# A change to a kernel

A Trainium2 kernel in raw Bass. Each change is traced through the code before it is run; then its result is given, and at the end why.

## The inputs

From the reference program:

~~~python
D_MODEL = 1024
BATCH = 1
SEQ = 512
DEPTH = 1
GRID_W = 64
CTX_LEN = 256
N_BRANCH = 4
MIX_WIDTH = D_MODEL // N_BRANCH
POOL_WINDOWS = (2, 4, 8, 16)
POOL_GROUPS = len(POOL_WINDOWS)
FNET_GROUPS = 4
HYENA_ORDER = 2
HYENA_BANDS = 16
HYENA_POS_DIM = 1 + 2 * HYENA_BANDS
HYENA_FILTER_HIDDEN = 64
HYENA_DECAY_TARGET = 1e-2
HYENA_FAST_DECAY = 0.3
HYENA_SLOW_DECAY = 1.5
HYENA_DECAY_SHIFT = 0.05
SHORT_CONV = 3
NA_HEAD_DIM = 64
NA_HEADS = MIX_WIDTH // NA_HEAD_DIM
NA_WIN_H = 8
NA_WIN_W = 16
FFN_HIDDEN = 2816
EPS = 1e-6
NEG_INF = -1e30
POOL_OFF = 0
FNET_OFF = POOL_OFF + MIX_WIDTH
HYENA_OFF = FNET_OFF + MIX_WIDTH
NA_OFF = HYENA_OFF + 3 * MIX_WIDTH
GATE_OFF = NA_OFF + 3 * MIX_WIDTH
IN_WIDTH = GATE_OFF + N_BRANCH * D_MODEL
N_MIXERS = 2
N_META = 16
FOX_HEADS = 16
FOX_HEAD_DIM = D_MODEL // FOX_HEADS
FOX_Q_BLOCK = 128
HGRN_EXPAND = 128
HGRN_HEADS = D_MODEL // HGRN_EXPAND
HGRN_DK = HGRN_EXPAND
HGRN_DV = D_MODEL // HGRN_HEADS
HGRN_CHUNK = 64
def setup_inputs(seed=0):
    out = dict(first_inputs(seed))
    for name, value in second_inputs(seed + 1).items():
        if name != "x":
            out[name + "_2"] = value
    return out
def setup_inputs(seed=0):
    import zlib
    import numpy as np
    out = dict(_drawn_inputs(seed))
    spreads = {}
    factors = {'ctx': 3.453,
     'b_mod': 4.329,
     'norm1_g': 8.0,
     'norm2_g': 7.646,
     'pool_scale': 8.0,
     'hyena_conv_b': 8.0,
     'hyena_filt_w1': 5.405,
     'hyena_filt_b1': 8.0,
     'hyena_filt_w2': 5.805,
     'hyena_filt_b2': 8.0,
     'hyena_filt_w3': 5.415,
     'hyena_filt_b3': 8.0,
     'hyena_freq': 8.0,
     'na_rpb': 8.0,
     'ffn_conv_b': 8.0,
     'attn_norm_2': 8.0,
     'ffn_norm_2': 3.906,
     'final_norm_2': 2.888,
     'fox_q_norm_2': 8.0,
     'fox_k_norm_2': 8.0}
    for name, (base, spread) in spreads.items():
        noise = np.random.default_rng([zlib.crc32(name.encode()), seed]).standard_normal(out[name].shape)
        drawn = base * np.exp(spread * noise) if base else spread * noise
        out[name] = jnp.asarray(drawn.astype(out[name].dtype))
    for name, factor in factors.items():
        out[name] = (out[name] * factor).astype(out[name].dtype)
    return out
~~~

## The kernel

This version passes the check below. Parts that the changes do not touch are left out, as marked.

~~~python
import math
import numpy as np
import concourse.bass as bass
from concourse import mybir
from concourse.alu_op_type import AluOpType as ALU
F32 = mybir.dt.float32
F32R = mybir.dt.float32r
ACT = mybir.ActivationFunctionType
AX = mybir.AxisListType
L = 512
NT = 528
D = 1024
EPS = 1e-6
PHASES = []
NPE = [0]
TWO_PI = 2.0 * math.pi
C1 = 6.28125
C2 = 0.0019350051879882812
C3 = TWO_PI - C1 - C2
MAGIC = 12582912.0
VEC = [("b_mod", 48), ("norm1_g", 8), ("norm2_g", 8), ("pool_scale", 2), ("conv_w", 18), ("conv_b", 6),
       ("skip", 4), ("fconv_w", 66), ("fconv_b", 22), ("final_g", 8), ("attn_g", 8), ("ffn_g", 8),
       ("final2_g", 8), ("cc", 16), ("q_g", 1), ("k_g", 1), ("f_b1", 1), ("f_b2", 1), ("f_freq", 1),
       ("fox_b", 1)]
VOFF = {}
NV = 0
# ... lines 27 to 30 left out
    def __init__(self, fn, waits, sem, amount):
        self.fn, self.waits, self.sem, self.amount = fn, waits, sem, amount
        self.used = False
        self.value = 0
class Queue:
    def __init__(self, sem):
        self.sem, self.items, self.last = sem, [], None
    def put(self, fn, after=(), chain=True, sem=None, amount=1):
        waits = [t for t in after if t is not None]
        if chain and self.last is not None:
            waits.append(self.last)
        for t in waits:
            t.used = True
        tok = Tok(fn, waits, sem or self.sem, amount)
        self.items.append(tok)
        self.last = tok
        return tok
    def count(self, totals):
        for t in self.items:
            if t.used or t.amount == 16:
                totals[id(t.sem)] = totals.get(id(t.sem), 0) + t.amount
                t.value = totals[id(t.sem)]
# ... lines 53 to 65 left out
def build(nc, A, out):
    U8 = 1024
    base = (nc.sbuf_base + 31) // 32 * 32
    def sbt(name, shape, dt, off):
        return nc.alloc_sbuf_tensor_at(name, shape, dt, offset=base + off)
    PS = nc.alloc_psum_tensor("PS", [128, 4096], F32)
    def bank(b, n=512, p0=0, p1=128, off=0):
        return PS[p0:p1, b * 512 + off:b * 512 + off + n]
    def sem(name):
        return nc.alloc_semaphore(name)
    PE, V, S, G, SP = (Queue(sem(n)) for n in ("s_pe", "s_dve", "s_act", "s_pool", "s_sp"))
    def mm(o, l, r, start, stop, after=()):
        NPE[0] += 2 if l.dtype == F32 else 1
        return PE.put(lambda e: e.matmul(o, l, r, start=start, stop=stop), after, chain=False)
    def tr(o, i, ident, after=()):
        NPE[0] += 1
        return PE.put(lambda e: e.transpose(o, i, ident), after, chain=False)
    def act(o, i, f, after=(), bias=None, scale=1.0, accum=None):
        kw = {} if bias is None else {"bias": bias}
        if accum is not None:
            kw["accum_out"] = accum
        return S.put(lambda e: e.activation(o, i, f, scale=scale, **kw), after)
    def tt(o, a, b, op, after=(), q=None):
        return (q or V).put(lambda e: e.tensor_tensor(o, a, b, op), after)
    def ts(o, a, s1, s2, op0, op1=None, after=(), q=None):
        if op1 is None:
            return (q or V).put(lambda e: e.tensor_scalar(o, a, s1, None, op0), after)
        return (q or V).put(lambda e: e.tensor_scalar(o, a, s1, s2, op0, op1), after)
    def stt(o, a, s, b, op0, op1, after=()):
        return V.put(lambda e: e.scalar_tensor_tensor(o, a, s, b, op0, op1), after)
    def cp(o, a, after=(), q=None):
        return (q or V).put(lambda e: e.tensor_copy(o, a), after)
    def rcp(o, a, after=()):
        return V.put(lambda e: e.reciprocal(o, a), after)
    def rmax(o, a, after=(), negate=False):
        return V.put(lambda e: e.tensor_reduce(o, a, AX.X, ALU.max, negate=negate), after)
    def memset(q, o, v, after=()):
        return q.put(lambda e: e.memset(o, v), after)
    nload = [0]
    def load(dst, src, after=(), q=None):
        nload[0] += 1
        s = sem(f"ld{nload[0]}")
        return (q or SP).put(lambda e: e.dma_start(dst, src), after, chain=False, sem=s, amount=16)
    VT = sbt("VT", [128, NV], F32, 0)
    ID = sbt("ID", [128, 128], F32, 1024 + 128)
    ONE = sbt("ONE", [128, 128], F32, 1664)
    MASK = sbt("MASK", [128, 128], F32, 2176)
    MODT = sbt("MODT", [128, 96], F32, 2688)
    SM = sbt("SM", [128, 256], F32, 3072)
    CACT = sbt("CACT", [128, 16], F32, 4096)
    CTMP = sbt("CTMP", [128, 16], F32, 4160)
    RST = sbt("RST", [128, 528], F32, 4224)
    FIX = 6400
    assert NV * 4 <= 1152
    WS = sbt("WS", [128, 3, 2048], F32, FIX)
    WH = sbt("WH", [128, 2, 2048], F32R, FIX + 24 * U8)
    WL = sbt("WL", [128, 2, 2048], F32R, FIX + 40 * U8)
    XO = FIX + 56 * U8
    XH = sbt("XH", [128, 8, NT], F32R, XO)
    XL = sbt("XL", [128, 8, NT], F32R, XO + 16896)
    SQ = sbt("SQ", [128, 8, NT], F32, XO + 16896)
    ZO = XO + 33792
    HH = sbt("HH", [128, 22, L], F32R, ZO)
    HL = sbt("HL", [128, 22, L], F32R, ZO + 45056)
    X = sbt("X", [128, 8, L], F32, ZO + 90112)
    TO = ZO + 90112 + 16384
    T = [sbt(f"T{i}", [128, L], F32, TO + 2048 * i) for i in range(3)]
    assert base + TO + 3 * 2048 <= nc.sbuf_usable_end, (base + TO + 6144, nc.sbuf_usable_end)
    def vec(name, i=0, p0=0, p1=128):
        c = VOFF[name] + i
        return VT[p0:p1, c:c + 1]
# ... lines 137 to 152 left out
    def cols(w, c, n, raw=False, k0=0, k1=8):
        chunks.append((raw, k1 - k0, n, [(0, w[:, k0:k1, c:c + n])]))
# ... lines 155 to 184 left out
    class Stream:
        def __init__(self):
            self.at = -1
            self.loaded = 0
            self.split = 0
            self.landed = {}
            self.left = {}
            self.conv = {}
            self.nconv = 0
            self.done = {}
            self.place = {}
            self.hold = False
            self.at_done = False
        def resume(self):
            self.hold = False
            self.done[self.nconv - 1] = self.done[self.nconv - 2] = PE.last
            self.at_done = True
# ... lines 202 to 231 left out
        def next(self):
            if self.at >= 0:
                if self.at_done:
                    self.at_done = False
                elif self.at in self.conv:
                    self.done[self.conv[self.at][2]] = PE.last
                elif self.at not in self.left:
                    self.left[self.at] = [PE.last]
            self.at += 1
            j = self.at
            self.loads()
            self.convert(j)
            if j + 1 in self.landed and not self.hold:
                self.convert(j + 1)
            self.loads()
            raw, nk, n, parts = chunks[j]
            if raw:
                v = WS[:, j % 3, 0:nk * n].rearrange("p (k n) -> p k n", k=nk)
                return v, None, self.landed[j]
            s = self.place[j]
            vh = WH[:, s, 0:nk * n].rearrange("p (k n) -> p k n", k=nk)
            vl = WL[:, s, 0:nk * n].rearrange("p (k n) -> p k n", k=nk)
            return vh, vl, [self.conv[j][0], self.conv[j][1]]
    W = Stream()
    free = {b: [] for b in range(8)}
    t_rst = [None]
    ring = [0]
    def take(b):
        r = free[b]
        free[b] = []
        return r
    def nextbank(banks=(0, 1, 2)):
        ring[0] += 1
        return banks[ring[0] % len(banks)]
    def prod(o, terms, after=(), first=True, last=True):
        n = len(terms)
        for i, (lh, ll, rh, rl) in enumerate(terms):
            t = mm(o, lh, rh, first and i == 0, False, after if i == 0 else ())
            t = mm(o, lh, rl, False, False)
            t = mm(o, ll, rh, False, last and i == n - 1)
        return t
    def prod32(o, terms, after=()):
        n = len(terms)
        for i, (l, r) in enumerate(terms):
            t = mm(o, l, r, i == 0, i == n - 1, after if i == 0 else ())
        return t
    def split(hi, lo, full, after=()):
        h = act(hi, full, ACT.Copy, after=after)
        l = tt(lo, full, hi.bitcast(F32), ALU.subtract, after=[h, *after])
        return [h, l]
    class Stats:
        def __init__(self, n, tiles=T):
            self.tiles = tiles
            self.n, self.k, self.free = n, 0, [None, None]
            self.blocks = [(x, min(128, n - x)) for x in range(0, n, 128)]
            self.started = False
        def to_banks(self, tile, t, last):
            fr = [] if self.started else [b for i in range(len(self.blocks)) for b in take(3 + i)]
            for i, (x, w) in enumerate(self.blocks):
                u = mm(bank(3 + i, 1, p1=w), tile[:, x:x + w], ONE[:, 0:1], not self.started, last,
                       [t, t_one, *fr] if i == 0 else ())
            self.started = True
            return u
        def add(self, src, after, direct=False):
            k, n, acc = self.k, self.n, self.tiles[2]
            self.k += 1
            if k == 0:
                self.acc = act(acc[:, 0:n], src, ACT.Square, after=[*after, *t_t, V.last])
                return
            sq = self.tiles[k % 2][:, 0:n]
            s = act(sq, src, ACT.Square, after=[*after, *t_t, self.free[k % 2], *([V.last] if k < 3 else [])])
            if direct:
                self.free[k % 2] = self.to_banks(sq, s, False)
            else:
                self.acc = self.free[k % 2] = tt(acc[:, 0:n], acc[:, 0:n], sq, ALU.add, after=[s, self.acc])
        def end(self, stat):
            blocks = self.blocks
            nb, w = len(blocks), blocks[0][1]
# ... lines 310 to 323 left out
    t_t = []
    def rms_stats(after, src, n, stat, direct=()):
        st = Stats(n)
        for k in range(8):
            st.add(src(k), after[k], k in direct)
        return st.end(stat)
    def rms_apply(st, src, n, c0, scales, shifts, dst, sq, ready=(), full=False):
        b, t = st
        rinv = b if isinstance(b, bass.AP) else bank(b, n)
# ... lines 333 to 357 left out
    def prodk(outs, terms_of, after, ready_k):
        for k in range(8):
            for x, o in enumerate(outs):
                lh, ll, rh, rl = terms_of[x][k]
                w = [*after, *ready_k[k]] if x == 0 else ()
                mm(o, lh, rh, k == 0, False, w)
                mm(o, lh, rl, False, False)
                t = mm(o, ll, rh, False, k == 7)
        return t
# ... lines 367 to 369 left out
    MROW = [sbt(f"MROW{i}", [2, 256], F32, ZO + (110 + i) * U8) for i in range(2)]
    def mark(name):
        PHASES.append((name, NPE[0]))
# ... lines 373 to 375 left out
    CA = CACT[:, :].rearrange("p (j k) -> p j k", j=2)
    MT = MODT[:, :].rearrange("p (m j) -> p m j", j=2)
    MODB = 7
    t_mod = {}
    def modchunk(i):
        w, _, ready = W.next()
        b = MODB - i % 2
        fr = take(b)
# ... lines 384 to 388 left out
        def rest():
            for m in range(2):
                t = mm(bank(b, 2, off=256 + 2 * m), mrow[:, 128 * m:128 * m + 128], ID[0:2, 0:2], True, True,
                       [row, t_id])
            t_mrow[i % 2] = [t]
            for m in range(2):
                mb = 2 * i + m
                v = ts(MODT[:, 2 * mb:2 * mb + 2], bank(b, 2, off=256 + 2 * m), vec("b_mod", mb), None, ALU.add,
                       after=[t, t_vec])
                t_mod[mb] = v
            free[b] = [v]
        return rest
    MACC = sbt("MACC", [128, 256], F32, ZO + 111 * U8)
    MSRC = sbt("MSRC", [128, 2, 4, 256], F32, ZO + 64 * U8)
    l_ms = [None, None]
    def mload(i, h, after):
        src = A["w_mod"][512 * h:512 * h + 512, 256 * i:256 * i + 256].rearrange("(k p) n -> p k n", p=128)
        l_ms[h] = load(MSRC[:, h, :, :], src, [after], G)
# ... lines 407 to 416 left out
        def rest():
            fr = take(MODB)
            for m in range(2):
                t = mm(bank(MODB, 1, off=m), MACC[:, 128 * m:128 * m + 128], ONE[:, 0:1], True, True, [v, *fr])
            t_macc[:] = [t]
            o = MODT[:, 4 * i:4 * i + 4].rearrange("p (m j) -> p m j", j=2)[:, :, 0]
            u = tt(o, bank(MODB, 2), VT[:, 2 * i:2 * i + 2], ALU.add, after=[t])
            free[MODB] = [u]
            t_mod[2 * i] = t_mod[2 * i + 1] = u
        return rest
    mark("hyena filters")
    def zone(name, shape, dt, k):
        return sbt(name, shape, dt, ZO + int(k * U8))
    KR = zone("KR", [128, 4, L], F32, 0)
    KI = zone("KI", [128, 4, L], F32, 8)
    FC = zone("FC", [128, 4, 1024], F32, 16)
    FH = zone("FH", [128, 4, 2, L], F32, 32)
    FP = zone("FP", [128, 4, L], F32, 48)
    FM = zone("FM", [128, 4, L], F32, 56)
    FD = zone("FD", [128, 4, 256], F32, 64)
    FW3 = zone("FW3", [65, 1024], F32, 68)
    FT = zone("FT", [33, L], F32, 72)
    FW1 = zone("FW1", [33, 64], F32, 74)
    FW2 = zone("FW2", [64, 64], F32, 74.25)
    FA = zone("FA", [64, L], F32, 75)
    FK = zone("FK", [64, L], F32, 77)
    FS1 = zone("FS1", [65, L], F32, 79)
    FAB = zone("FAB", [128, 2, L], F32, 81)
    FN = zone("FN", [128, 2, 256], F32, 85)
# ... lines 446 to 455 left out
    def sine(o, pre, bname, after, busy=()):
        a = ts(FA[:, :], pre, vec(bname, 0, 0, 64), vec("f_freq", 0, 0, 64), ALU.add, ALU.mult,
               after=[*after, *busy, t_vec])
        ts(FK[:, :], FA[:, :], 1.0 / TWO_PI, MAGIC, ALU.mult, ALU.add)
        ts(FK[:, :], FK[:, :], -MAGIC, None, ALU.add)
        for c in (C1, C2, C3):
            stt(FA[:, :], FK[:, :], -c, FA[:, :], ALU.mult, ALU.add)
        c = ts(FA[:, :], FA[:, :], 3.1415925, -3.1415925, ALU.min, ALU.max)
        s = act(o, FA[:, :], ACT.Sin, after=[c])
        return a, s
# ... lines 466 to 473 left out
    free[3] = free[4] = [s2]
# ... lines 475 to 478 left out
    ST = SM[:, 240:252]
# ... lines 480 to 516 left out
        free[absb[o]] = [c]
    mark("modulation of the first norm")
    CTX = zone("CTX", [128, 8, 256], F32, 16)
# ... lines 520 to 524 left out
    def scal(col):
        return lambda k: SM[:, col + k:col + k + 1]
    def vecs(name):
        return lambda k: vec(name, k)
    def modcol(part, j=0):
        return lambda k: MT[:, 8 * part + k, j:j + 1]
    def xdst(c0, n):
        return lambda k: (XH[:, k, c0:c0 + n], XL[:, k, c0:c0 + n])
    xn = rms_apply(xst, xk, L, 0, scal(A1), modcol(0), xdst(0, L), SQ, [t_a1])
    FNF = FN[:, :, :].rearrange("p o c -> p (o c)")
    for j in range(4):
        for kind, (src, dst) in enumerate(((FP, KR), (FM, KI))):
# ... lines 537 to 544 left out
    HCH = zone("HCH", [128, 8, 256], F32R, 24)
    HCL = zone("HCL", [128, 8, 256], F32R, 32)
    SQC = zone("SQC", [128, 8, 256], F32, 72)
    def terms(w, wl, c, n=128, tok=(0, L), XX=(XH, XL), nk=8, k0=0):
        return [(w[:, k, c:c + n], wl[:, k, c:c + n], XX[0][:, k0 + k, tok[0]:tok[1]],
                 XX[1][:, k0 + k, tok[0]:tok[1]]) for k in range(nk)]
    def terms_t(w, wl, tok, XX=(XH, XL)):
        return [(XX[0][:, k, tok[0]:tok[1]], XX[1][:, k, tok[0]:tok[1]], w[:, k, :], wl[:, k, :])
                for k in range(8)]
    def flat(x):
        return [t for y in x for t in y]
    mark("projections")
    YH = zone("YH", [128, 8, L], F32R, 72)
    YL = zone("YL", [128, 8, L], F32R, 88)
    PU = zone("PU", [128, 2, NT], F32, 47.75)
    FU = zone("FU", [128, 2, L], F32, 43.75)
    HV = zone("HV", [128, 6, L], F32, 52)
    Q1 = zone("Q1", [128, 2, L], F32, 64)
    K1 = zone("K1", [128, 2, L], F32, 68)
    V1 = zone("V1", [128, 4, 256], F32, 20)
    KC = zone("KC", [128, 2, 256], F32, 16)
    VC = zone("VC", [128, 2, 256], F32, 18)
    m1 = memset(G, PU[:, :, 0:8], 0.0, [t_filter, t_fpe])
    m2 = memset(G, PU[:, :, 520:528], 0.0)
    def conv3(dst, src, w, bias, after):
        a = act(dst, src, ACT.Identity, after=after, bias=bias, scale=w[1])
        stt(dst[:, 1:L], src[:, 0:L - 1], w[0], dst[:, 1:L], ALU.mult, ALU.add, [a])
        return stt(dst[:, 0:L - 1], src[:, 1:L], w[2], dst[:, 0:L - 1], ALU.mult, ALU.add)
    CLS = zone("CLS", [128, 4, 1024], F32, 88)
    CC = zone("CC", [128, 256], F32, 110.25)
    AB = zone("AB", [128, 4, 2, 256], F32, 80)
    l_cls = load(CLS[:, :, :], A["four_l"].rearrange("(k p) n -> p k n", p=128), [*flat(xn), V.last, S.last], G)
    l_cc = load(CC[:, :], A["four_c"], [*flat(xn), V.last, S.last], G)
    CNT = zone("CNT", [128, 2, L], F32, 72)
    PW = zone("PW", [128, 2, 128], F32, 111.25)
# ... lines 580 to 583 left out
    PR = zone("PR", [128, 2, L], F32, 106.125)
    def windows(part):
        if part == 0:
            for m in range(2):
                tt(P2[:, m, 1:528], PU[:, m, 0:527], PU[:, m, 1:528], ALU.add,
                   [pj["pool", 0], pj["pool", 1], m2, *flat(cn), PE.last])
            for m in range(2):
                tt(P4[:, m, 2:527], P2[:, m, 1:526], P2[:, m, 3:528], ALU.add)
            return tt(P8[:, 4:525], P4[:, 1, 2:523], P4[:, 1, 6:527], ALU.add)
        tt(PR[64:128, 1, :], P8[64:128, 4:516], P8[64:128, 12:524], ALU.add)
        cp(PR[0:64, 0, :], P2[0:64, 0, 8:520])
        cp(PR[64:128, 0, :], P4[64:128, 0, 8:520])
        cp(PR[0:64, 1, :], P8[0:64, 8:520])
        tt(CNT[:, :, :], PR[:, :, :], CNT[:, :, :], ALU.mult, [l_cnt])
        return tt(CNT[:, :, :], CNT[:, :, :], PU[:, :, 8:520], ALU.subtract)
    pj = {}
    for i in range(8):
        w, wl, ready = W.next()
        if i < 7:
            if i == 0:
                bb = [nextbank(), nextbank()]
                tf = prodk([bank(b) for b in bb], [terms(w, wl, 128 * m) for m in range(2)],
                           [*ready, *take(bb[0]), *take(bb[1])], xn)
            for m in range(2):
                if i == 0:
                    b, t = bb[m], tf
                else:
                    b = nextbank()
                    t = prod(bank(b), terms(w, wl, 128 * m), [*ready, *flat(xn), *take(b)])
                if i == 0:
                    pj["pool", m] = v = cp(PU[:, m, 8:520], bank(b), [t, m2])
                elif i == 1:
                    pj["fnet", m] = v = act(FU[:, m, :], bank(b), ACT.Copy, [t])
                elif i < 5:
                    c = 2 * (i - 2) + m
                    pj["hy", c] = v = conv3(HV[:, c, :], bank(b), [vec("conv_w", 6 * x + c) for x in range(3)],
                                            vec("conv_b", c), [t, t_fpe])
                elif i == 5:
                    pj["q", m] = v = act(Q1[:, m, :], bank(b), ACT.Copy, [t], scale=0.125)
                else:
                    pj["k", m] = v = act(K1[:, m, :], bank(b), ACT.Copy, [t])
                free[b] = [v]
            if i == 6:
                for m in range(2):
                    b = nextbank()
                    t = prod(bank(b, 256), terms(w, wl, 128 * m, tok=(0, 256), XX=(HCH, HCL)),
                             [*ready, *flat(cn), *take(b)])
                    pj["kc", m] = v = act(KC[:, m, :], bank(b, 256), ACT.Copy, [t])
                    free[b] = [v]
        else:
            for c in range(4):
                b = nextbank()
                t = prod(bank(b, 256), terms_t(w, wl, (128 * c, 128 * c + 128)), [*ready, *take(b)])
                pj["v", c] = v = act(V1[:, c, :], bank(b, 256), ACT.Copy, [t])
                free[b] = [v]
            for c in range(2):
                b = nextbank()
                t = prod(bank(b, 256), terms_t(w, wl, (128 * c, 128 * c + 128), XX=(HCH, HCL)), [*take(b)])
                pj["vc", c] = v = act(VC[:, c, :], bank(b, 256), ACT.Copy, [t])
                free[b] = [v]
        if i == 0:
# ... lines 645 to 647 left out
        if i == 2:
            cn = rms_apply(cstat.end(ST), lambda k: CTX[:, k, :], 256, 0, scal(AC), modcol(0, 1),
                           lambda k: (HCH[:, k, :], HCL[:, k, :]), SQC, [t_a1, t_fpe])
            l_cnt = load(CNT[:, :, :], A["inv_cnt"], flat(cn), G)
        if i in (5, 6):
            t_win = windows(i - 5)
    t_pe_proj = PE.last
    DM = zone("DM", [128, 4, 1024], F32, 24)
    l_dm = load(DM[:, :, :], A["dct4"].rearrange("(k p) n -> p k n", p=128), [t_pe_proj], G)
    def half(m):
        return 64 * (m % 2), 64 * (m % 2) + 64
    mark("fourier mixer")
    ab = {}
    for tb in range(4):
        b = nextbank()
        fr = take(b)
        for fb in range(2):
            t = mm(bank(b, 256, off=256 * fb), FU[:, fb, 128 * tb:128 * tb + 128], CC[:, :], True, True,
                   [l_cc, pj["fnet", 0], pj["fnet", 1], *fr])
        ab[tb] = v = cp(AB[:, tb, :, :].rearrange("p f n -> p (f n)"), bank(b), [t, pj["fnet", 1]])
        free[b] = [v]
    ysplit = {}
    for fb in range(2):
        b = nextbank()
        t = prod32(bank(b), [(AB[:, tb, fb, 128 * x:128 * x + 128], CLS[:, tb, 512 * x:512 * x + 512])
                             for tb in range(4) for x in range(2)], [l_cls, ab[3], *take(b)])
        v = cp(T[0][:, :], bank(b), [t])
        free[b] = [v]
        ysplit["f", fb] = [T, v, t]
        if fb == 0:
            a0 = v
            cpx = cp(T[1][:, :], T[0][:, :], [v])
        else:
            t_fn = t
    split(YH[:, 2, :], YL[:, 2, :], T[1][:, :], [cpx, t_fn])
    t_fs = split(YH[:, 3, :], YL[:, 3, :], T[0][:, :], [v, t_fn])
    mark("pooling mixer")
    for m in range(2):
        b = nextbank()
        t = mm(bank(b), PW[:, m, :], CNT[:, m, :], True, True, [t_win, l_pw, *take(b)])
        c = act(T[m][:, :], bank(b), ACT.Copy, [t, *t_fs], scale=vec("pool_scale", m))
        free[b] = [c]
        t_ps = split(YH[:, m, :], YL[:, m, :], T[m][:, :], [c, t_fn])
    mark("hyena mixer")
    ZT = zone("ZT", [128, 4, 256], F32, 43.75)
    ZS = zone("ZS", [128, 4, L], F32, 80)
    YP = zone("YP", [128, 4, L], F32, 96)
# ... lines 695 to 697 left out
    for n in range(2):
# ... lines 699 to 708 left out
        for j in range(4):
# ... lines 710 to 717 left out
            zc, zs = ZS[:, j, 0:256], ZS[:, j, 256:512]
            kc, ks = KR[:, j, 256 * n:256 * n + 256], KI[:, j, 256 * n:256 * n + 256]
            tp = T[2][:, 0:256]
            tt(YP[:, j, 0:256], zc, kc, ALU.mult, [a])
            tt(tp, zs, ks, ALU.mult)
            tt(YP[:, j, 0:256], YP[:, j, 0:256], tp, ALU.subtract)
            tt(YP[:, j, 256:512], zc, ks, ALU.mult)
            tt(tp, zs, kc, ALU.mult)
            t_yp = tt(YP[:, j, 256:512], YP[:, j, 256:512], tp, ALU.add)
        for cb in range(2):
            b = nextbank((5, 6))
            t = prod32(bank(b), [(YP[:, j, 256 * x + 128 * cb:256 * x + 128 * cb + 128],
                                  DM[:, j, 512 * x:512 * x + 512]) for j in range(4) for x in range(2)],
                       [t_yp, *take(b)])
            v = stt(Z1[:, cb, :] if n == 0 else T[cb][:, :], zsrc[:, cb, :], vec("skip", 2 * n + cb), bank(b),
                    ALU.mult, ALU.add, [t, t_ps[0]])
# ... lines 734 to 739 left out
        zsrc = Z1[:, :, :]
    t_hpe = t
    for cb in range(2):
        t_hs = split(YH[:, 4 + cb, :], YL[:, 4 + cb, :], T[cb][:, :], [v, t_hpe])
    mark("neighbourhood attention")
    TR = zone("TR", [64, 60, 64], F32, 0)
    BM = zone("BM", [128, 4, 896], F32, 24)
    BAND = zone("BAND", [128, 64], F32, 38)
    JJ = zone("JJ", [64, 2, 128], F32, 38.5)
    NTP = [zone(f"NTP{i}", [128, 768], F32, 52 + 3 * i) for i in range(3)]
    NPT = [zone(f"NPT{i}", [128, 6, 128], F32, 40 + 3 * i) for i in range(2)]
    AT = zone("AT", [128, 4, 4], F32, 49)
    l_tr = load(TR[:, :, :], A["rpb_rows"], [t_yp], G)
    l_bd = load(BAND[:, :], A["band"], [t_hpe], G)
    l_jj = load(JJ[:, :, :], A["flip"], [t_hpe], G)
    t_bm = None
    for h in range(4):
        for c in range(2):
            b = nextbank()
            s0 = 1 + 7 * c
            fr = take(b)
            for x in range(2):
                t = mm(bank(b, 448), JJ[:, x, :],
                       TR[:, 15 * h + s0 - x:15 * h + s0 - x + 7, :].rearrange("p a k -> p (a k)"),
                       x == 0, x == 1, [l_tr, l_jj, *fr])
            t_bm = tt(BM[:, h, 448 * c:448 * c + 448].rearrange("p (s k) -> p s k", k=64),
                      bank(b, 448).rearrange("p (s k) -> p s k", k=64),
                      BAND[:, :].unsqueeze(1).broadcast_to([128, 7, 64]), ALU.add, [t, l_bd])
            free[b] = [t_bm]
    def attention(units, scores, soften, chunks_of, pt, values, finish):
        done = {}
        def part_c(n):
            values(n, done[n])
            finish(n)
        sc = {0: scores(0)}
        pr = {0: soften(0, sc[0])}
        for n in range(units):
            if n + 1 < units:
                sc[n + 1] = scores(n + 1)
            done[n] = pt(n, pr[n])
            if n >= 1:
                part_c(n - 1)
            if n + 1 < units:
                pr[n + 1] = soften(n + 1, sc[n + 1])
        part_c(units - 1)
    def softmax(tile, w, stat, extra, after):
        m = rmax(stat[:, 0:1], tile[:, 0:w], after, negate=True)
        e = act(tile[:, 0:w], tile[:, 0:w], ACT.Exp, [m], bias=stat[:, 0:1], accum=stat[:, 1:2])
        rcp(stat[:, 2:3], stat[:, 1:2], [e])
        return ts(tile[:, 0:w], tile[:, 0:w], stat[:, 2:3], None, ALU.mult)
    pe_tr = {}
    pv_last = {}
    def na_scores(n):
        h, i = n // 4, n % 4
        b = (0, 4)[n % 2]
        a0, a1 = half(h)
        q = Q1[a0:a1, h // 2, 128 * i:128 * i + 128]
        fr = [*take(b), *take(b + 1), pj["q", h // 2], pj["k", h // 2], pj["kc", h // 2]]
        mm(bank(b), q, K1[a0:a1, h // 2, :], True, True, fr)
        return mm(bank(b + 1, 256), q, KC[a0:a1, h // 2, :], True, True)
    def na_soften(n, t):
        h, i = n // 4, n % 4
        b = (0, 4)[n % 2]
        tile = NTP[n % 3]
        old = pe_tr.get(n - 3)
        s0 = 64 * (6 - 2 * i)
        v = tt(tile[:, 0:512], bank(b), BM[:, h, s0:s0 + 512], ALU.add, [t, t_bm, old, t_hs[0]])
        c = cp(tile[:, 512:768], bank(b + 1, 256))
        free[b] = [c]
        free[b + 1] = [c]
        return softmax(tile, 768, AT[:, n % 4, :], None, [])
    def na_pt(n, p):
        fr = [*take(2), *take(3), p]
        for c in range(6):
            t = tr(PS[:, 1024 + 128 * c:1152 + 128 * c], NTP[n % 3][:, 128 * c:128 * c + 128], ID[:, :], fr)
        pe_tr[n] = t
        s = act(NPT[n % 2][:, :, :].rearrange("p c q -> p (c q)"), PS[:, 1024:1792], ACT.Copy,
                [t, pv_last.get(n - 2)])
        free[2] = free[3] = [s]
        return s
    def na_values(n, ready):
        h, i = n // 4, n % 4
        a0, a1 = half(h)
        b = 6 + h // 2
        fr = [ready, *take(b), *[pj["v", c] for c in range(4)], pj["vc", 1]]
        for c in range(6):
            v = V1[:, c, 64 * h:64 * h + 64] if c < 4 else VC[:, c - 4, 64 * h:64 * h + 64]
            t = mm(PS[a0:a1, 512 * b + 128 * i:512 * b + 128 * i + 128], v, NPT[n % 2][:, c, :], c == 0, c == 5,
                   fr if c == 0 else ())
        pv_last[n] = t
    def na_finish(n):
        if n % 8 != 7:
            return
        m = n // 8
        c = act(T[m][:, :], bank(6 + m), ACT.Copy, [pv_last[n], *t_hs])
        free[6 + m] = [c]
        split(YH[:, 6 + m, :], YL[:, 6 + m, :], T[m][:, :], [c])
    attention(16, na_scores, na_soften, None, na_pt, na_values, na_finish)
    t_y = [S.last, V.last]
    t_na_pe = PE.last
    mark("gates and branches")
    GT = [zone("GT0", [128, 8, L], F32, 0), zone("GT1", [128, 8, L], F32, 48)]
    MGH = zone("MGH", [128, 8, L], F32R, 16)
    MGL = zone("MGL", [128, 8, L], F32R, 32)
    gt_free = [[t_na_pe, *t_y], [t_na_pe, *t_y]]
    mg = []
    later = []
    for h in range(2):
        mload(8, h, t_na_pe)
    META = sbt("META", [128, 8, 16], F32, ZO + 110 * U8 + 256)
    l_meta = load(META[:, :, :], A["metaT"].rearrange("(k p) n -> p k n", p=128), [t_na_pe], G)
    allb = (0, 1, 2)
    for dd in range(4):
        g = GT[dd % 2]
        tg = {}
        for b4 in range(4):
            w, wl, ready = W.next()
            for m in range(2):
# ... lines 858 to 861 left out
                if later:
                    later.pop()()
            later.append(modchunk_v(8 + 4 * dd + b4))
        w, wl, ready = W.next()
        for m in range(2):
# ... lines 867 to 883 left out
    MSQ = [sbt(f"MSQ{i}", [128, 16], F32, ZO + 112 * U8 + 64 * i) for i in range(3)]
    MRMS = sbt("MRMS", [128, 16], F32, ZO + 112 * U8 + 192)
# ... lines 886 to 890 left out
    st = Stats(L)
    for i in range(4):
        w, wl, ready = W.next()
# ... lines 894 to 940 left out
        st = Stats(L)
# ... lines 942 to 963 left out
    def meta_apply():
        meta.extend(rms_apply((MRMS[:, :], t_mrms), mk, 16, 0, vecs("attn_g"), None, xdst(0, 16), SQ, [t_upe]))
    st = ffn_down(hid, modcol(5), meta_apply)
# ... lines 967 to 970 left out
    QT = zone("QT", [128, 8, L], F32, 0)
    KT = zone("KT", [128, 8, NT], F32, 16)
    VH = zone("VH", [128, 5, 1024], F32R, 32.5)
    VL = zone("VL", [128, 5, 1024], F32R, 52.5)
    FG = [zone(f"FG{m}", [128, L], F32, 72.5 + 2 * m) for m in range(7)] + [T[0]]
    SQQ = [zone(f"SQQ{i}", [128, NT], F32, 33 + 2.25 * i) for i in range(2)]
    SQH = zone("SQH", [128, 2, NT], F32R, 37.5)
    SQL = zone("SQL", [128, 2, NT], F32R, 42)
    E2 = zone("E2", [16, 8, 128], F32, 72.5)
    E2R = zone("E2R", [16, 8, 128], F32R, 72.5)
    KQ = zone("KQ", [16, NT], F32, 76.5)
    KQH = zone("KQH", [16, NT], F32R, 78.75)
    KQL = zone("KQL", [16, NT], F32R, 81)
    E16 = zone("E16", [128, 8, 16], F32, 83.25)
    E16R = zone("E16R", [128, 8, 16], F32R, 83.25)
    CT = sbt("CT", [16, NT], F32, TO + 2048)
    CQ = sbt("CQ", [128, 4, 16], F32, TO + 4224)
    BT = sbt("BT", [128, 4, 4], F32, TO + 4480)
# ... lines 989 to 994 left out
    def headsum(m, src, n, t, pieces):
        s = act(SQQ[m % 2][:, 0:n], src, ACT.Square, [t, sq_free[m % 2]])
        h = act(SQH[:, m % 2, 0:n], SQQ[m % 2][:, 0:n], ACT.Copy, [t_dn])
        l = tt(SQL[:, m % 2, 0:n], SQQ[m % 2][:, 0:n], SQH[:, m % 2, 0:n].bitcast(F32), ALU.subtract,
               [h, sq_free[m % 2], t_dn])
        def products(fr):
            for o, a, e in pieces:
                mm(o, E16R[:, m, :], SQH[:, m % 2, a:e], m == 0, False, [l, t_e16, *fr])
                tq = mm(o, E16R[:, m, :], SQL[:, m % 2, a:e], False, m == 7)
            sq_free[m % 2] = tq
            return tq
        return s, products
    t_kq = [None]
    def headrms(sums, last, n):
        s = act(KQ[:, 0:n], sums, ACT.Sqrt, [last, t_eps], bias=SM[0:16, 255:256], scale=1.0 / 64)
        r = rcp(KQ[:, 0:n], KQ[:, 0:n], [s])
        h = act(KQH[:, 0:n], KQ[:, 0:n], ACT.Copy, [r, t_kq[0]])
        return s, tt(KQL[:, 0:n], KQ[:, 0:n], KQH[:, 0:n].bitcast(F32), ALU.subtract, [h])
# ... lines 1013 to 1035 left out
        w, wl, ready = W.next()
# ... lines 1037 to 1056 left out
        w, wl, ready = W.next()
# ... lines 1058 to 1079 left out
        w, wl, ready = W.next()
# ... lines 1081 to 1094 left out
    FB = sbt("FB", [16, NT], F32, TO + 6144)
    FE = zone("FE", [16, NT], F32, 82)
    FO = zone("FO", [16, NT], F32, 84.25)
    w, wl, ready = W.next()
    fr = [*take(4), *take(5)]
# ... lines 1100 to 1103 left out
    free[4] = free[5] = [v]
# ... lines 1105 to 1108 left out
    v = memset(V, FO[:, :], 1.0, [t])
    v = V.put(lambda e: e.tensor_tensor_scan(CT[:, :], FO[:, :], FB[:, :], 0.0, ALU.mult, ALU.add))
    t_scan = v
    tgt = []
    for i in range(4):
        if i == 3:
            W.hold = True
        w, wl, ready = W.next()
        for m in range(2):
# ... lines 1118 to 1120 left out
            free[b] = [s]
            tgt.append(s)
        if i == 1:
            fr = take(0)
            for x in range(4):
                t = tr(bank(0, 16, off=16 * x), CT[:, 16 + 128 * x:144 + 128 * x], ID[0:16, 0:16], [t_scan, *fr])
            t_cq = cp(CQ[:, :, :].rearrange("p i h -> p (i h)"), bank(0, 64), [t])
            free[0] = [t_cq]
            t_ct = ts(CT[:, :], CT[:, :], -1.0, None, ALU.mult)
    t_last_proj = PE.last
    def room(name, shape, dt, k):
        return sbt(name, shape, dt, XO + int(k * U8))
    KS = [room(f"KS{i}", [128, NT], F32R, 2.0625 * i) for i in range(2)]
    NM = [room(f"NM{i}", [128, 1344], F32, 8.25 + 5.25 * i) for i in range(2)]
    NCK = [room(f"NCK{i}", [128, NT], F32, (18.75, 29)[i]) for i in range(2)]
    FTP = [room(f"FTP{i}", [128, NT], F32, 20.8125 + 2.0625 * i) for i in range(3)]
    FTP.append(sbt("FTP3", [128, NT], F32, TO + 6144))
    TF = room("TF", [128, L], F32, 27)
    WO = (FIX + 24 * U8, FIX + 40 * U8)
    PT = [[sbt(f"PT{g}{j}", [128, 1920], F32R, WO[j] + 6656 * g) for j in range(2)] for g in range(2)]
    PM = [room(f"PM{j}", [16, L], F32R, 4.125 + 2 * j) for j in range(2)]
    QS = [sbt(f"QS{i}", [128, L], F32R, WO[i] + 14 * U8) for i in range(2)]
    QO = zone("QO", [128, 8, L], F32R, 0)
    KO = zone("KO", [128, 8, NT], F32R, 16)
    mark("fox attn")
    units = [(h, i) for h in range(16) for i in range(4)]
    U0 = [0, 144, 416, 816]
    l_nck, t_nm, t_score, t_ttr, t_exp, t_p, t_tr, t_pt, t_pv, conv = {}, {}, {}, {}, {}, {}, {}, {}, {}, {}
    t_xo = []
    t_pm = {}
    def fx_bias(h):
        src = CT[h:h + 1, :].unsqueeze(1).broadcast_to([1, 128, NT])
        l_nck[h] = l = load(NCK[h % 2][:, :], src, [t_ct, t_last_proj, t_nm.get(4 * h - 5)])
        for i in range(4):
            w = 144 + 128 * i
            o = NM[h % 2]
            g = ts(o[:, U0[i]:U0[i] + w], NCK[h % 2][:, 0:w], CQ[:, i, h:h + 1], None, ALU.add,
                   after=[l, t_cq, t_ttr.get(4 * (h - 2) + i), t_last_proj], q=G)
            d = o[:, U0[i] + w - 128:U0[i] + w]
            t_nm[4 * h + i] = tt(d, d, MASK[:, :], ALU.add, [t_mask], q=G)
    def fx_split(m, x):
        src, n = (KT[:, m, :], NT) if x else (QT[:, m, :], L)
        hi, lo = (KS if x else QS)[m % 2], (KO if x else QO)[:, m, :]
        conv[m, x] = split(hi[:, 0:n], lo, src, [t_last_proj, tqn, tkn, t_score.get(8 * (m - 2) + 7)])
    def fx_scores(n):
        h, i = units[n]
        a0, a1 = half(h)
        m = h // 2
        b = n % 2
        w = 144 + 128 * i
        off = 248 if i == 3 else 0
        pieces = [(0, 264), (264, 528)] if i == 3 else [(0, w)]
        fr = [*take(b), *(take(2) if i == 3 else ()), *conv[m, 0], *conv[m, 1]]
        ql, qh = QO[a0:a1, m, 128 * i:128 * i + 128], QS[m % 2][a0:a1, 128 * i:128 * i + 128]
# ... lines 1175 to 1180 left out
    def fx_max(n):
        h, i = units[n]
        w = 144 + 128 * i
        o = 512 * (n % 2) + (248 if i == 3 else 0)
        src, nm, tile = PS[:, o:o + w], NM[h % 2][:, U0[i]:U0[i] + w], FTP[n % 4]
        acc = BT[:, n % 4, 0:1]
        t_ttr[n] = v = V.put(lambda e: e.tensor_tensor_reduce(tile[:, 0:w], src, nm, -1.0, 3.0e38, ALU.add, ALU.min,
                                                             acc), [t_score[n], t_nm[n], t_tr.get(n - 4)])
        free[n % 2] = [v]
        if i == 3:
            free[2] = [v]
    def fx_exp(n):
        w = 144 + 128 * units[n][1]
        tile = FTP[n % 4]
        t_exp[n] = act(tile[:, 0:w], tile[:, 0:w], ACT.Exp, [t_ttr[n]], bias=BT[:, n % 4, 0:1], scale=-1.0,
                       accum=BT[:, n % 4, 1:2])
    def fx_rcp(n):
        t_p[n] = rcp(BT[:, n % 4, 2:3], BT[:, n % 4, 1:2], [t_exp[n]])
    def fx_scale(n):
        w = 144 + 128 * units[n][1]
        tile = FTP[n % 4]
        t_p[n] = act(tile[:, 0:w], tile[:, 0:w], ACT.Copy, [t_p[n]], scale=BT[:, n % 4, 2:3])
    def fx_tr(n):
        h, i = units[n]
        tile = FTP[n % 4]
        fr = [*take(3 + n % 2), *(take(5) if i == 0 else ()), t_p[n]]
        for c in range(i + 1):
            t = tr(bank(3 + n % 2, 128, off=128 * c), tile[:, 16 + 128 * c:144 + 128 * c], ID[:, :], fr)
        t_tr[n] = tr(bank(5, 128, p1=16, off=128 * i), tile[:, 0:16], ID[:, :], fr)
    def fx_parts(n, j):
        h, i = units[n]
        out = [(PT[h % 2][j][:, 128 * i:128 * i + 384 * (i + 1)].rearrange("p (c s) -> p c s", s=384)[:, :, 0:128],
                bank(3 + n % 2, 128 * (i + 1)).rearrange("p (c q) -> p c q", q=128), t_pv.get(h - 2))]
        if i == 3:
            out.append((PM[j][:, :], bank(5, p1=16), t_pm.get(h - 1)))
        return out
    def fx_hi(n):
        for o, src, old in fx_parts(n, 0):
            t_pt[n] = act(o, src, ACT.Copy, [t_tr[n], old])
    def fx_lo(n):
        for (o, src, old), (hi, _, _) in zip(fx_parts(n, 1), fx_parts(n, 0)):
            v = tt(o, src, hi.bitcast(F32), ALU.subtract, [t_pt[n], old])
            if o.shape[0] == 128:
                free[3 + n % 2] = [v]
        if units[n][1] == 3:
            free[5] = [v]
        t_pt[n] = v
    def fx_values(h, c):
        m = h // 2
        a0, a1 = half(h)
# ... lines 1231 to 1234 left out
        vh, vl = (z[0:p, c, 128 * m:128 * m + 128] for z in (VH, VL))
        ph, pl = ((PM[j][:, :] if c == 4 else PT[h % 2][j][:, 4 * q0:3 * q0 + 512]) for j in range(2))
# ... lines 1237 to 1245 left out
        free[b] = [v]
# ... lines 1247 to 1282 left out
    st = Stats(L)
    for i in range(4):
        w, wl, ready = W.next()
# ... lines 1286 to 1305 left out
    st = ffn_down(hid, None)
# ... lines 1307 to 1320 left out
        def _(e):
            PE.emit(e)
        @block.vector
        def _(e):
            V.emit(e)
        @block.scalar
        def _(e):
            S.emit(e)
        @block.gpsimd
        def _(e):
            G.emit(e)
        @block.sync
        def _(e):
            SP.emit(e)
            for s, v in end:
                e.wait_ge(s, v)
def constants():
# ... lines 1338 to 1358 left out
    tt = np.arange(L)
    inv = np.zeros((128, 2, L))
    for g, win in enumerate((2, 4, 8, 16)):
        lo = np.clip(tt - win // 2, 0, L)
        hi = np.clip(tt - win // 2 + win, 0, L)
# ... lines 1364 to 1367 left out
    band = np.tile(np.where(ok, 0.0, -1e30), (2, 1))
# ... lines 1369 to 1383 left out
def pack(x):
    A = {}
    vecs = np.zeros((128, NV), np.float32)
    def put(name, a):
        vecs[:a.shape[0], VOFF[name]:VOFF[name] + a.shape[1]] = a
    def cols(a):
        return a.reshape(-1, 128).T
# ... lines 1391 to 1436 left out
def kernel(**inputs):
# ... lines 1438 to 1444 left out
    for name, a in arrays.items():
        a = np.ascontiguousarray(a)
        feed[f"in_{name}"] = a
        aps[name] = nc.dram_tensor(f"in_{name}", a.shape, _mybir.dt.from_np(a.dtype), kind="ExternalInput").ap()
    out = nc.dram_tensor("out_0", (D, L), _mybir.dt.float32, kind="ExternalOutput").ap()
# ... lines 1450 to 1453 left out
~~~

## The check

Each version is built for the chip and then run in the instruction-level simulator with its race detector on. The run must end, and the outputs must be finite and agree with the reference within bounds. A version can fail by a data race, a semaphore race, a deadlock, NaN or inf, wrong values, a read of memory that it has not written, or a refusal by the build. The simulator fills memory that was never written with NaN and refuses most reads of bytes that still belong to an earlier tile.

## Change 1, to the kernel above

~~~diff
--- before.py
+++ after.py
@@ -598,6 +598,8 @@
         return tt(CNT[:, :, :], CNT[:, :, :], PU[:, :, 8:520], ALU.subtract)
     pj = {}
     for i in range(8):
+        if i == 7:
+            W.hold = True
         w, wl, ready = W.next()
         if i < 7:
             if i == 0:
@@ -656,6 +658,14 @@
     l_dm = load(DM[:, :, :], A["dct4"].rearrange("(k p) n -> p k n", p=128), [t_pe_proj], G)
     def half(m):
         return 64 * (m % 2), 64 * (m % 2) + 64
+    WO = (FIX + 24 * U8, FIX + 40 * U8)
+    Q1H = sbt("Q1H", [128, 2, L], F32R, WO[0] + 12 * U8)
+    K1H = sbt("K1H", [128, 2, L], F32R, WO[1] + 12 * U8)
+    Q1L = zone("Q1L", [128, 2, L], F32R, 64)
+    K1L = zone("K1L", [128, 2, L], F32R, 68)
+    KCL = zone("KCL", [128, 2, 256], F32R, 16)
+    qks = split(Q1H[:, :, :], Q1L[:, :, :], Q1[:, :, :], [pj["q", 0], pj["q", 1], t_pe_proj])
+    qks += split(K1H[:, :, :], K1L[:, :, :], K1[:, :, :], [pj["k", 0], pj["k", 1], t_pe_proj])
     mark("fourier mixer")
     ab = {}
     for tb in range(4):
@@ -746,9 +756,6 @@
     BM = zone("BM", [128, 4, 896], F32, 24)
     BAND = zone("BAND", [128, 64], F32, 38)
     JJ = zone("JJ", [64, 2, 128], F32, 38.5)
-    NTP = [zone(f"NTP{i}", [128, 768], F32, 52 + 3 * i) for i in range(3)]
-    NPT = [zone(f"NPT{i}", [128, 6, 128], F32, 40 + 3 * i) for i in range(2)]
-    AT = zone("AT", [128, 4, 4], F32, 49)
     l_tr = load(TR[:, :, :], A["rpb_rows"], [t_yp], G)
     l_bd = load(BAND[:, :], A["band"], [t_hpe], G)
     l_jj = load(JJ[:, :, :], A["flip"], [t_hpe], G)
@@ -766,75 +773,106 @@
                       bank(b, 448).rearrange("p (s k) -> p s k", k=64),
                       BAND[:, :].unsqueeze(1).broadcast_to([128, 7, 64]), ALU.add, [t, l_bd])
             free[b] = [t_bm]
-    def attention(units, scores, soften, chunks_of, pt, values, finish):
-        done = {}
-        def part_c(n):
-            values(n, done[n])
-            finish(n)
-        sc = {0: scores(0)}
-        pr = {0: soften(0, sc[0])}
-        for n in range(units):
-            if n + 1 < units:
-                sc[n + 1] = scores(n + 1)
-            done[n] = pt(n, pr[n])
-            if n >= 1:
-                part_c(n - 1)
-            if n + 1 < units:
-                pr[n + 1] = soften(n + 1, sc[n + 1])
-        part_c(units - 1)
-    def softmax(tile, w, stat, extra, after):
-        m = rmax(stat[:, 0:1], tile[:, 0:w], after, negate=True)
-        e = act(tile[:, 0:w], tile[:, 0:w], ACT.Exp, [m], bias=stat[:, 0:1], accum=stat[:, 1:2])
-        rcp(stat[:, 2:3], stat[:, 1:2], [e])
-        return ts(tile[:, 0:w], tile[:, 0:w], stat[:, 2:3], None, ALU.mult)
-    pe_tr = {}
-    pv_last = {}
+    KCH = zone("KCH", [128, 2, 256], F32R, 40)
+    VHN = zone("VHN", [128, 6, 256], F32R, 42)
+    VLN = zone("VLN", [128, 6, 256], F32R, 48)
+    NTP = [zone(f"NTP{i}", [128, 768], F32, 52 + 3 * i) for i in range(4)]
+    AT = zone("AT", [128, 4, 8], F32, 39.5)
+    NPT = [[sbt(f"NPT{g}{j}", [128, 6, 2, 128], F32R, WO[j] + 6 * U8 * g) for j in range(2)] for g in range(2)]
+    kcs = split(KCH[:, :, :], KCL[:, :, :], KC[:, :, :], [pj["kc", 0], pj["kc", 1], t_hpe])
+    split(VHN[:, 0:4, :], VLN[:, 0:4, :], V1[:, :, :], [*[pj["v", c] for c in range(4)], t_hpe, t_yp])
+    vs = split(VHN[:, 4:6, :], VLN[:, 4:6, :], VC[:, :, :], [pj["vc", 0], pj["vc", 1]])
+    n_score, n_ttr, n_exp, n_p, n_tr, n_pt, n_pv = {}, {}, {}, {}, {}, {}, {}
     def na_scores(n):
         h, i = n // 4, n % 4
-        b = (0, 4)[n % 2]
+        m, b, b2 = h // 2, n % 2, (2, 5)[n % 2]
         a0, a1 = half(h)
-        q = Q1[a0:a1, h // 2, 128 * i:128 * i + 128]
-        fr = [*take(b), *take(b + 1), pj["q", h // 2], pj["k", h // 2], pj["kc", h // 2]]
-        mm(bank(b), q, K1[a0:a1, h // 2, :], True, True, fr)
-        return mm(bank(b + 1, 256), q, KC[a0:a1, h // 2, :], True, True)
-    def na_soften(n, t):
+        qh, ql = (x[a0:a1, m, 128 * i:128 * i + 128] for x in (Q1H, Q1L))
+        fr = [*take(b), *take(b2), *qks, *kcs]
+        for o, kh, kl in ((bank(b), K1H[a0:a1, m, :], K1L[a0:a1, m, :]),
+                          (bank(b2, 256), KCH[a0:a1, m, :], KCL[a0:a1, m, :])):
+            mm(o, qh, kh, True, False, fr)
+            mm(o, qh, kl, False, False)
+            t = mm(o, ql, kh, False, True)
+        n_score[n] = t
+    def na_max(n):
         h, i = n // 4, n % 4
-        b = (0, 4)[n % 2]
-        tile = NTP[n % 3]
-        old = pe_tr.get(n - 3)
+        tile, st = NTP[n % 4], AT[:, n % 4, :]
         s0 = 64 * (6 - 2 * i)
-        v = tt(tile[:, 0:512], bank(b), BM[:, h, s0:s0 + 512], ALU.add, [t, t_bm, old, t_hs[0]])
-        c = cp(tile[:, 512:768], bank(b + 1, 256))
-        free[b] = [c]
-        free[b + 1] = [c]
-        return softmax(tile, 768, AT[:, n % 4, :], None, [])
-    def na_pt(n, p):
-        fr = [*take(2), *take(3), p]
+        src, bm = bank(n % 2), BM[:, h, s0:s0 + 512]
+        v = V.put(lambda e: e.tensor_tensor_reduce(tile[:, 0:512], src, bm, -1.0, 3.0e38, ALU.add, ALU.min,
+                                                   st[:, 0:1]), [n_score[n], t_bm, n_tr.get(n - 4), t_hs[0]])
+        free[n % 2] = [v]
+        n_ttr[n] = rmax(st[:, 1:2], bank((2, 5)[n % 2], 256), negate=True)
+        n_p[n] = tt(st[:, 2:3], st[:, 0:1], st[:, 1:2], ALU.min)
+    def na_exp(n):
+        tile, st = NTP[n % 4], AT[:, n % 4, :]
+        act(tile[:, 0:512], tile[:, 0:512], ACT.Exp, [n_p[n]], bias=st[:, 2:3], scale=-1.0, accum=st[:, 3:4])
+        n_exp[n] = act(tile[:, 512:768], bank((2, 5)[n % 2], 256), ACT.Exp, [n_score[n]], bias=st[:, 2:3],
+                       accum=st[:, 4:5])
+        free[(2, 5)[n % 2]] = [n_ttr[n], n_exp[n]]
+    def na_rcp(n):
+        st = AT[:, n % 4, :]
+        tt(st[:, 3:4], st[:, 3:4], st[:, 4:5], ALU.add, [n_exp[n]])
+        n_p[n] = rcp(st[:, 5:6], st[:, 3:4])
+    def na_scale(n):
+        tile = NTP[n % 4]
+        n_p[n] = act(tile[:, :], tile[:, :], ACT.Copy, [n_p[n]], scale=AT[:, n % 4, 5:6])
+    def na_tr(n):
+        for x in range(2):
+            fr = [n_p[n], *take(3 + x)]
+            for c in range(3):
+                t = tr(bank(3 + x, 128, off=128 * c), NTP[n % 4][:, 384 * x + 128 * c:384 * x + 128 * c + 128],
+                       ID[:, :], fr)
+            n_tr[n, x] = t
+        n_tr[n] = t
+    def na_parts(n):
+        g = n // 2
+        n_pt[n] = []
+        for x in range(2):
+            hi, lo = (z[:, 3 * x:3 * x + 3, n % 2, :] for z in NPT[g % 2])
+            src = bank(3 + x, 384).rearrange("p (c q) -> p c q", q=128)
+            h = act(hi, src, ACT.Copy, [n_tr[n, x], n_pv.get(g - 2), t_pe_proj])
+            v = tt(lo, src, hi.bitcast(F32), ALU.subtract, [h])
+            free[3 + x] = [v]
+            n_pt[n].append(v)
+    def na_values(g):
+        h = g // 2
+        m, b = h // 2, 6 + h % 2
+        a0, a1 = half(h)
+        hi, lo = NPT[g % 2]
+        o = bank(b, 256, off=256 * (g % 2))
+        fr = [*n_pt[2 * g + 1], *vs, *(take(b) if g % 2 == 0 else ())]
         for c in range(6):
-            t = tr(PS[:, 1024 + 128 * c:1152 + 128 * c], NTP[n % 3][:, 128 * c:128 * c + 128], ID[:, :], fr)
-        pe_tr[n] = t
-        s = act(NPT[n % 2][:, :, :].rearrange("p c q -> p (c q)"), PS[:, 1024:1792], ACT.Copy,
-                [t, pv_last.get(n - 2)])
-        free[2] = free[3] = [s]
-        return s
-    def na_values(n, ready):
-        h, i = n // 4, n % 4
-        a0, a1 = half(h)
-        b = 6 + h // 2
-        fr = [ready, *take(b), *[pj["v", c] for c in range(4)], pj["vc", 1]]
-        for c in range(6):
-            v = V1[:, c, 64 * h:64 * h + 64] if c < 4 else VC[:, c - 4, 64 * h:64 * h + 64]
-            t = mm(PS[a0:a1, 512 * b + 128 * i:512 * b + 128 * i + 128], v, NPT[n % 2][:, c, :], c == 0, c == 5,
-                   fr if c == 0 else ())
-        pv_last[n] = t
-    def na_finish(n):
-        if n % 8 != 7:
-            return
-        m = n // 8
-        c = act(T[m][:, :], bank(6 + m), ACT.Copy, [pv_last[n], *t_hs])
-        free[6 + m] = [c]
-        split(YH[:, 6 + m, :], YL[:, 6 + m, :], T[m][:, :], [c])
-    attention(16, na_scores, na_soften, None, na_pt, na_values, na_finish)
+            vh, vl = (x[:, c, 128 * m:128 * m + 128] for x in (VHN, VLN))
+            ph, pl = (x[:, c, :, :].rearrange("p i q -> p (i q)") for x in (hi, lo))
+            mm(o, vh, ph, c == 0, False, fr)
+            mm(o, vh, pl, False, False)
+            t = mm(o, vl, ph, False, c == 5)
+        n_pv[g] = t
+        if g % 2:
+            c = act(T[m][a0:a1, :], bank(b, p0=a0, p1=a1), ACT.Copy, [t, *t_hs])
+            free[b] = [c]
+            if h % 2:
+                split(YH[:, 6 + m, :], YL[:, 6 + m, :], T[m][:, :], [c])
+    na_scores(0)
+    for n in range(16 + 5):
+        if n + 1 < 16:
+            na_scores(n + 1)
+        if 3 <= n < 19:
+            na_tr(n - 3)
+        if 2 <= n < 18:
+            na_scale(n - 2)
+        if 3 <= n < 19:
+            na_parts(n - 3)
+        if n < 16:
+            na_max(n)
+            na_exp(n)
+        if 1 <= n < 17:
+            na_rcp(n - 1)
+        if 5 <= n and n % 2:
+            na_values((n - 5) // 2)
+    W.resume()
     t_y = [S.last, V.last]
     t_na_pe = PE.last
     mark("gates and branches")
@@ -1136,7 +1174,6 @@
     FTP = [room(f"FTP{i}", [128, NT], F32, 20.8125 + 2.0625 * i) for i in range(3)]
     FTP.append(sbt("FTP3", [128, NT], F32, TO + 6144))
     TF = room("TF", [128, L], F32, 27)
-    WO = (FIX + 24 * U8, FIX + 40 * U8)
     PT = [[sbt(f"PT{g}{j}", [128, 1920], F32R, WO[j] + 6656 * g) for j in range(2)] for g in range(2)]
     PM = [room(f"PM{j}", [16, L], F32R, 4.125 + 2 * j) for j in range(2)]
     QS = [sbt(f"QS{i}", [128, L], F32R, WO[i] + 14 * U8) for i in range(2)]
~~~

### Trace

1. The diff, hunk by hunk.
 - Projection loop: `W.hold = True` at i=7, before `W.next()`.
 - After `l_dm`: `WO` moves here. Q1H and K1H lie at byte 12 KiB of WH and WL. Q1L, K1L and KCL lie on zones 64, 68 and 16. Two splits are added.
 - The old NTP, NPT and AT are removed.
 - Attention is rewritten: KCH at 40, VHN at 42, VLN at 48, four NTP from 52, AT at 39.5, NPT pairs in WH/WL. Scores use banks 0/1 and 2/5, transposes 3/4, values 6/7. `W.resume()` ends it.
 - The later `WO` line is removed.

2. Hold and the WH/WL bytes. Each buffer is 2·2048·4 = 16384 bytes. NPT[g][j] takes 6·2·128·4 = 6144 bytes, so g=0 fills 0..6 KiB and g=1 fills 6..12 KiB. Q1H and K1H take 2·512·4 = 4096 bytes, 12..16 KiB. The sum is exactly 16 KiB.
 Could converted chunk 8 share these bytes? `if j + 1 in self.landed and not self.hold` skips chunk 8 when chunk 7 is fetched. Chunk 7's readers end at `t_pe_proj`, which both Q1/K1 splits and the NPT writes name. `convert` is left out, but `resume` sets both recent `done` entries to `PE.last`, behind the last attention matmul. The overlay closes there.

3. In-place splits. Q1L is at 64, as Q1 is; K1L at 68, as K1 is; KCL at 16, as KC is. In `split`, the ScalarE copy reads the full value first. The subtract waits on `h`, then overwrites its own input at equal element positions. Later score matmuls read only Q1H/Q1L, K1H/K1L and KCH/KCL, with `*qks, *kcs`. The waits cover every writer.

4. Zone sizes, in KiB.
 - TR: 15360 bytes, 0..15. BM: 14336 bytes, 24..38. BAND: 38..38.25. JJ: 38.5..39.5.
 - AT: 4·8·4 = 128 bytes from 39.5. KCH: 2048 bytes, 40..42.
 - VHN: 6·256·4 = 6144 bytes, 42..48. VLN: the same size, 48..54.
 - NTP0: 768·4 = 3072 bytes, 52..55. NTP1: 55..58. NTP2: 58..61. NTP3: 61..64.
 VLN ends at 54 and NTP0 starts at 52, so they share 2048 bytes. Chunk c of VLN starts at 48+c, so chunks 4 and 5 (the low halves of VC) coincide with NTP0 columns 0..511.

5. Do those lifetimes overlap? `vs = split(VHN[:, 4:6, :], VLN[:, 4:6, :], ...)` writes the bytes on VectorE before the loop. `na_max(0)` writes `tile[:, 0:512]` with tile NTP0, later on the chained V queue. The first `na_values` call is at n=5 and reads `VLN[:, c, ...]` for c=4 and 5. The reads of all eight groups come after unit 0 has replaced the bytes, and nothing writes VLN again. The product `mm(o, vl, ph, ...)` therefore takes softmax data where the value residual belongs.

6. Are those reads at least ordered against NTP0's writers? Unit 4 also uses NTP0.
 - n=4: V issues na_max(4), then S issues na_exp(4).
 - n=5: PE issues scores(6), tr(2), then at the end values(0). scores(6) takes bank 0, freed by na_max(4), and bank 2, freed by `[n_ttr[n], n_exp[n]]` of unit 4. So na_max(4) and na_exp(4) precede values(0).
 - n=6: S issues na_scale(4), writing `tile[:, :]`, all of 52..55.
 na_scale(4) waits on `n_p[4]`, the reciprocal V issued at n=5, and on S's chain, whose previous item is na_exp(5).

7. Does that chain lead back to values(0)? At n=5, V holds parts(2), na_max(5) and rcp(4). Parts(2) depends on tr(2). Its `n_pv.get(g - 2)` for g=1 is `n_pv.get(-1)`, None. na_max(5) depends on `n_score[5]`, issued at n=4, and `n_tr.get(1)`, from n=4 as well. S at n=5 holds scale(3), parts(2) copies and exp(5), with the same sources. Each PE token named was issued before values(0).
 In the other direction, values(0) waits on `n_pt[1]`, `vs` and the bank 6 releases; none reaches na_scale(4). The tensor and scalar engines have separate instruction streams; the Trainium skill's architecture overview says that only semaphores order them. So PE's read of VLN chunks 4 and 5 and ScalarE's write of NTP0 are unordered.

8. The same at a middle and a late trip. values(2) is issued at n=9; na_scale(8) writes NTP0 at n=10 and hangs on rcp(8), V's n=9 work. `n_pv.get` for parts(6) at n=9, g=3, is n_pv[1], older than values(2). The pair is again unordered. values(4) at n=13 and na_scale(12) at n=14 repeat it. By contrast values(1), at n=7, waits n_pt[3], whose S copy at n=6 follows na_scale(4), so that pair is ordered.

9. Could the loop deadlock before this? First trips: scores(0), scores(1), max(0), exp(0); n=1 adds rcp(0); n=2 scale(0); n=3 tr(0), parts(0). Each waits on earlier work. Middle trip n=7: parts(4), g=2, waits n_pv[0], issued at n=5. Last: parts(15) at n=18, values(7) at n=19. No wait names a later instruction.

10. PSUM. Scores use bank n%2 and bank 2 or 5. VectorE's `rmax` precedes `na_exp` through `n_p[n]`, so V and S do not read bank 2/5 together. On banks 3 and 4 the subtract waits on `h`, and the next transposes take the subtract. For values, the odd group starts only after the even group's chain has ended, in other columns. The Trainium skill's PSUM page says a starting matmul clears bits over the bank but not data, so the finished half stays.

11. Arithmetic and operands. The fused reduction leaves -(s+bm) and its minimum; `rmax(..., negate=True)` gives the other negated maximum; the minimum of both is the negated overall maximum. Both exponentials use it with the matching signs, and rcp sums both accumulators. Each VectorE instruction has at most one PSUM tensor. These parts close.

12. Weighing. WH/WL sharing, banks and schedule close. The 2 KiB shared by VLN and NTP0 is certain. It spoils the residual product on every schedule and also leaves PE's reads unordered against na_scale(4), (8) and (12). The run has its race detector on, and that pair occurs during attention, before outputs are compared. The forecast is a data race, with wrong values behind it should the detector miss the pair.

Verdict before the run: it fails with a data race (chance of passing: 4 in 100).

### Result

The version read memory that it had not written, or went out of bounds.

~~~text
RuntimeError: Attempt to read data for sbuf tensor VLN_129 (id: 86) accessed memory that's potentially conflicting with
  - NTP0_130 (line 70, 
~~~

## Trying a fix

Steps 4 and 5 found this fault: the message's VLN_129 (id 86) is the interrupted read and NTP0_130 the later tile over zone 52..54; the text is cut after "line 70, ". VLN's last two chunks need their own bytes; VC's spent bytes at 18 supply them.

~~~diff
--- before.py
+++ after.py
@@ -776,5 +776,6 @@
     KCH = zone("KCH", [128, 2, 256], F32R, 40)
     VHN = zone("VHN", [128, 6, 256], F32R, 42)
-    VLN = zone("VLN", [128, 6, 256], F32R, 48)
+    VLN = zone("VLN", [128, 4, 256], F32R, 48)
+    VCL = zone("VCL", [128, 2, 256], F32R, 18)
     NTP = [zone(f"NTP{i}", [128, 768], F32, 52 + 3 * i) for i in range(4)]
     AT = zone("AT", [128, 4, 8], F32, 39.5)
@@ -782,5 +783,5 @@
     kcs = split(KCH[:, :, :], KCL[:, :, :], KC[:, :, :], [pj["kc", 0], pj["kc", 1], t_hpe])
     split(VHN[:, 0:4, :], VLN[:, 0:4, :], V1[:, :, :], [*[pj["v", c] for c in range(4)], t_hpe, t_yp])
-    vs = split(VHN[:, 4:6, :], VLN[:, 4:6, :], VC[:, :, :], [pj["vc", 0], pj["vc", 1]])
+    vs = split(VHN[:, 4:6, :], VCL[:, :, :], VC[:, :, :], [pj["vc", 0], pj["vc", 1]])
     n_score, n_ttr, n_exp, n_p, n_tr, n_pt, n_pv = {}, {}, {}, {}, {}, {}, {}
     def na_scores(n):
@@ -845,5 +846,6 @@
         fr = [*n_pt[2 * g + 1], *vs, *(take(b) if g % 2 == 0 else ())]
         for c in range(6):
-            vh, vl = (x[:, c, 128 * m:128 * m + 128] for x in (VHN, VLN))
+            vh = VHN[:, c, 128 * m:128 * m + 128]
+            vl = (VLN[:, c, :] if c < 4 else VCL[:, c - 4, :])[:, 128 * m:128 * m + 128]
             ph, pl = (x[:, c, :, :].rearrange("p i q -> p (i q)") for x in (hi, lo))
             mm(o, vh, ph, c == 0, False, fr)
~~~

Four chunks of VLN fill 48..52 exactly, so NTP0 starts behind them. VCL replaces VC in place as KCL does KC: the subtract waits for the copy, and the values wait on `vs`. Zone 18..20 was already read until attention ended, so its later owner meets the same lifetime. The NTP0 race of steps 7 and 8 goes too. The remaining risk is a fault after values(0), chiefly the weight stream's resume. Chance of passing: 88 in 100.

The patched version passed the check.

The run bears out that the shared bytes were what kept the change from passing; the patched version was not run on a chip. The patch cures the fault: both VC residual chunks stay live until `na_values`, with no added wait and no part of the change given up. Zone 18..20 was read until attention ended in the kernel before the change, but in change 1 its last reader is the VC split before the loop. Its later owner, MGH at 16..32, is written in left-out lines, so the passing run, not the printed code, shows that MGH's writes come after the reads of VCL. Putting NTP0 over V1's spent bytes and the other three NTP tiles from zone 55 would also separate them; that was not run.

## Why change 1 failed

The deciding rule is the stated check: most reads of bytes that belong to another tile are refused, as this one was. That `mm(o, vl, ph, False, c == 5)` in `values(0)` made the refused read is likely, being the first read of the shared chunks.

Before the change there were no residual tiles for the values: the matmuls read V1 and VC directly, and the three NTP tiles from zone 52 overlapped neither.

A chip would be harmed: by the code's own addresses, the residual product would take softmax data as values.

The trace in hindsight. Steps 4 and 5 reached the real cause, bytes and reader included; step 12 chose the wrong kind of failure. It said the race "occurs during attention, before outputs are compared" and weighed it only against wrong values. It left out that the check "refuses most reads of bytes that still belong to an earlier tile", although step 5 had described a read of bytes that another tile had taken.

The printed order favoured the refusal. `values(0)` is issued at n=5, and step 6 shows `na_max(4)` and `na_exp(4)` ordered before it, so the foreign bytes are there on every schedule. The racing write, `na_scale(4)`, is issued only at n=6, on another engine and unordered with the read. The refusal needs only that `values(0)` reads before `na_scale(4)` is issued, as in the printed order, so it was the likelier report.

The unordered pairs of steps 7 and 8 hold on recount, but no run reported them as a race. The patched version has none of these pairs, since VLN and VCL lie outside every NTP tile.

To carry over. When a change packs new tensors into hand-placed zones, add up each one's end in bytes against the next start. An overlap alone is no fault where the accesses are ordered, as VCL over VC shows; it matters when nothing orders them, or when a tensor is still to be read after another has replaced its bytes. Where that order is settled, expect the checker to refuse the read before any later race over the same bytes.
